# A change to a kernel

A Trainium2 kernel in raw Bass. Each change is traced through the code before it is run; then its result is given, and at the end why.

## The inputs

From the reference program:

~~~python
D_MODEL = 1024
BATCH = 1
SEQ = 256
DEPTH = 2
CHUNK = 64
MEM_LEN = 256
Q_BLOCK = 128
RMS_EPS = 1e-6
NEG_INF = -1e30
FOX_HEAD_DIM = 64
FOX_HEADS = (D_MODEL // 2) // FOX_HEAD_DIM
DIFF_QK_DIM = 64
DIFF_V_DIM = 2 * DIFF_QK_DIM
DIFF_HEADS = (D_MODEL // 2) // DIFF_V_DIM
ATTN_IN_WIDTH = 3 * FOX_HEADS * FOX_HEAD_DIM + FOX_HEADS + DIFF_HEADS * (4 * DIFF_QK_DIM + DIFF_V_DIM)
MLSTM_HEADS = 4
MLSTM_V_DIM = D_MODEL // MLSTM_HEADS
MLSTM_QK_DIM = MLSTM_V_DIM // 2
MLSTM_CONV = 4
MLSTM_IN_WIDTH = 2 * MLSTM_HEADS * MLSTM_QK_DIM + 2 * MLSTM_HEADS * MLSTM_V_DIM + 2 * MLSTM_HEADS
XATTN_HEADS = 4
XATTN_HEAD_DIM = D_MODEL // XATTN_HEADS
D_FF = 256 * math.ceil(8 * D_MODEL / 3 / 256)
FFN_CONV = 3
N_EVEN = (DEPTH + 1) // 2
N_ODD = DEPTH // 2
GRID_W = 64
CTX_LEN = 256
ROPE_BASE = 10000.0
EPS = 1e-6
MLA_HEADS = 8
MLA_NOPE = 64
MLA_ROPE = 32
MLA_QK = MLA_NOPE + MLA_ROPE
MLA_V = 64
MLA_Q_RANK = 384
MLA_KV_RANK = 256
GQA_HEADS = 8
GQA_KV_HEADS = 2
def setup_inputs(seed=0):
    out = dict(first_inputs(seed))
    for name, value in second_inputs(seed + 1).items():
        if name != "x":
            out[name + "_2"] = value
    return out
def setup_inputs(seed=0):
    import zlib
    import numpy as np
    out = dict(_drawn_inputs(seed))
    spreads = {}
    factors = {'mix_norm': 2.738,
     'xattn_norm': 8.0,
     'mem_norm': 8.0,
     'ffn_norm': 3.289,
     'diff_lk1': 8.0,
     'diff_lq2': 8.0,
     'diff_subln': 5.982,
     'mlstm_b_i': 64.0,
     'mlstm_head_norm': 8.0,
     'ffn_conv_b': 3.367,
     'final_norm': 2.994,
     'ctx_2': 3.317,
     'b_mod_2': 4.074,
     'g_norm1_2': 8.0,
     'g_norm2_2': 6.572,
     'g_cq_2': 8.0,
     'g_ckv_2': 8.0,
     'g_qn_mla_2': 8.0,
     'g_kn_mla_2': 8.0,
     'g_qn_gqa_2': 8.0,
     'g_kn_gqa_2': 8.0,
     'conv_b_2': 8.0}
    for name, (base, spread) in spreads.items():
        noise = np.random.default_rng([zlib.crc32(name.encode()), seed]).standard_normal(out[name].shape)
        drawn = base * np.exp(spread * noise) if base else spread * noise
        out[name] = __import__('jax').numpy.asarray(drawn.astype(out[name].dtype))
    for name, factor in factors.items():
        out[name] = (out[name] * factor).astype(out[name].dtype)
    return out
~~~

## The kernel

This version passes the check below. Parts that the changes do not touch are left out, as marked.

~~~python
from contextlib import ExitStack
import numpy as np
import concourse.bass as bass
from concourse import mybir
F32 = mybir.dt.float32
ALU = mybir.AluOpType
ACT = mybir.ActivationFunctionType
AX_X = mybir.AxisListType.X
P = 128
D = 1024
DK = D // P
T = 256
# ... lines 13 to 33 left out
    st.append(("foxin", cut(down_tiles(w, DK, range(8)) + down_tiles(w, DK, range(8), col=1544)
                            + wide_tiles(w, DK, 1024) + wide_tiles(w, DK, 2568))))
    st.append(("memv0", [wide_tiles(kv1, DK, D)]))
# ... lines 37 to 143 left out
    def tick(self, sem, *label):
        self.value[sem] = self.value.get(sem, 0) + 1
        assert label not in self.found, label
        self.found[label] = (sem, self.value[sem], 0)
        if self.open is not None:
            self.open.append(label)
        return self.handles[sem], 1
# ... lines 151 to 155 left out
    def of(self, *label, turn=0, back=0):
        if self.known is None:
            return self.handles["tensor_done"], 1
        sem, value, per_turn = self.known[label]
        return self.handles[sem], value + (turn - back) * per_turn if per_turn else value
# ... lines 161 to 166 left out
        self.before = dict(self.c.value)
# ... lines 168 to 180 left out
def two_blocks(nc, x_in, mem_in, ctx_in, c_in, small_in, weights_in, mod_in, out, known):
# ... lines 182 to 186 left out
    with ExitStack() as ctx:
# ... lines 188 to 195 left out
        tick, of = C.tick, C.of
        TD, SD, VD, GD = "tensor_done", "scalar_done", "vector_done", "gpsimd_done"
# ... lines 198 to 200 left out
        XN = sb("XN", [P, DK, 2 * T])
        SQ = sb("SQ", [P, DK, 2 * T])
# ... lines 203 to 216 left out
        PS = ctx.enter_context(nc.psum_tensor("PS", [P, 8, 512], F32))
# ... lines 218 to 224 left out
        MEMN = [area(10240, DK, T), XN[:, :, T:2 * T]]
        KM = [area(0, DK, T), X[:, :, T:2 * T]]
        VM = [area(2048, DK, T), SQ[:, :, T:2 * T]]
# ... lines 228 to 232 left out
        H = area(0, FM, 512)
# ... lines 234 to 251 left out
        QG = area(10240, 4, 512)
        KG = area(12288, 512)
        VG = area(12800, 4, P)
        FR = area(13312, 4, 512)
        OM = area(15360, 4, 512)
        OQ = area(17408, 4, 512)
        OF = SQ[:, 0:4, :]
        CQ = area(15360, 3, 512)
        CKV = area(16896, 2, 512)
        AB = spare[0][:, 0:2, :].rearrange("p r (l e) -> p r l e", l=2)
        Y = area(0, 8, 512)
        GT = PR
# ... lines 264 to 278 left out
        def claim(pe, bank):
            for label in lent.pop(bank, []):
                pe.wait_ge(*of(*label))
        def lend(bank, *labels):
            lent[bank] = list(labels)
        class Stream:
            slab, tile = 0, 0
        def next_tiles(pe, n=1):
            g, t = Stream.slab, Stream.tile
            if g == 0 and t == 0:
                pe.wait_ge(sems["landed_first"], 16)
            elif g == 0 and t == DK:
                pe.wait_ge(sems["landed_second"], 16)
            elif t == 0 or (g == 0 and t == 2 * DK):
                pe.wait_ge(sems[f"landed{g % 2}"], 16 * (g // 2 + 1))
            assert t + n <= len(table[g][1])
            Stream.tile += n
            return slots[g % 2][:, t * P:(t + n) * P]
        def used(mm):
            if Stream.tile == len(table[Stream.slab][1]):
                mm.then_inc(*tick(TD, "slab", Stream.slab))
# ... lines 300 to 302 left out
        def finish(mm, *label):
            s = used(mm)
            if s:
                C.found[label] = C.found[s]
            else:
                mm.then_inc(*tick(TD, *label))
        def tensor_norm(pe, s, units, first=0, end=None):
            for u, un in list(enumerate(units))[first:end]:
                bank = 6 + u % 2
                claim(pe, bank)
                last = len(un["pieces"]) - 1
                pieces = [0, last] if last else [0]
                chunks_of = lambda j: un["pieces"][j][2][:1] if j == 0 and last > 1 else un["pieces"][j][2]
                n = sum(len(chunks_of(j)) for j in pieces)
                i = 0
                for j in pieces:
                    chunks = chunks_of(j)
                    pe.wait_ge(*(of(s, "folded", u) if j == 0 and last > 1 else of(s, "sq", u, j)))
                    for chunk in chunks:
                        mm = pe.matmul(PS[0:un["parts"], bank, 0:un["n"]], un["ones"], chunk,
                                       start=i == 0, stop=i == n - 1)
                        i += 1
                mm.then_inc(*tick(TD, s, "ms", u))
                lend(bank, (s, "w", u))
        def scalar_square(act, s, units, u, j):
# ... lines 328 to 330 left out
            act.activation(sq, src, ACT.Square).then_inc(*tick(SD, s, "sq", u, j))
        def scalar_root(act, s, units, u):
# ... lines 333 to 336 left out
            act.activation(RT[0:un["parts"], u % 2, 0:un["n"]], un["pieces"][0][2][0], ACT.Sqrt)\
                .then_inc(*tick(SD, s, "rt", u))
        def scalar_shifts(act, s, units, u):
            for j, (o, _, _, shift, _) in enumerate(units[u]["outs"]):
                if shift is not None:
                    act.wait_ge(*of(s, "scaled", u, j))
                    act.activation(o, o, ACT.Identity, bias=shift).then_inc(*tick(SD, s, "out", u, j))
        def scalar_norm(act, s, units, after=()):
# ... lines 345 to 373 left out
        def vector_norm(dve, s, units, outs=True):
# ... lines 375 to 403 left out
        def norm_x(s, src, dst, gain, ready, segs, shift=None, scale=1.0, span=None):
# ... lines 405 to 412 left out
            return [dict(pieces=pieces, parts=P, ones=ones, n=n, scale=1.0 / D, eps="plain", outs=outs,
                         ready=ready, ring=2)]
        def tensor_linear(pe, s, jobs, j0=0):
            for j, job in enumerate(jobs, j0):
                claim(pe, job["bank"])
                last = len(job["groups"]) - 1
                for i, (o, terms) in enumerate(job["groups"]):
                    for k, (lhs, rhs, label) in enumerate(terms):
# ... lines 421 to 435 left out
                        mm = pe.matmul(o, l, r, start=k == 0, stop=k == len(terms) - 1,
                                       skip_group_check=True)
# ... lines 438 to 461 left out
                    op(eng).then_inc(*tick(sem, s, "read", j, r))
# ... lines 463 to 514 left out
        LATE = {u: [] for u in range(12)}
# ... lines 516 to 643 left out
        def scalar_up_seven(act, s, segs):
            n, _, centre = conv_spec(s[0], segs)
            h = n // 2
            if s[0] == "a":
                act.wait_ge(sems["loaded_c"], 16 * (int(s[1]) + 1))
                act.activation(MODC, MODC, ACT.Silu).then_inc(*tick(SD, s, "silu_c"))
            def body(i, turn, m):
# ... lines 651 to 661 left out
                for half in (1, 0):
                    if half == 0 and not start:
                        act.wait_ge(*w_of(s, "c12", i, turn))
                    act.activation(hb[:, half, :], src[half], ACT.Identity, bias=conv_col(s, m - 1, half, 3),
                                   scale=conv_col(s, m - 1, half, centre))\
                        .then_inc(*w_tick(s, SD, f"bias{half}", i, turn))
                if turn is not None or i < FM:
# ... lines 669 to 671 left out
                    act.activation(P1C[:, 0:h], PS[:, i % 2, 0:h], ACT.Copy).then_inc(*w_tick(s, SD, "p1_copied", i, turn))
                act.wait_ge(*w_of(s, "conv", i, turn))
                act.activation(hb[:, 0, :], hb[:, 0, :], ACT.Gelu_apprx_tanh if s[0] == "a" else ACT.Silu)\
                    .then_inc(*w_tick(s, SD, "act", i, turn))
# ... lines 676 to 756 left out
        def gpsimd_up_seven(pool, s, n, early=None):
# ... lines 758 to 769 left out
            def body(i, turn, m):
# ... lines 771 to 778 left out
                dst = H[:, m - 1, 0:n] if turn is None else H[:, bass.ds(m - 1, 1), 0:n]
                pool.tensor_tensor(dst, hb[:, 0, :], hb[:, 1, :], ALU.mult).then_inc(*w_tick(s, GD, "h", i, turn))
# ... lines 781 to 816 left out
        def tensor_down_seven(pe, s, pairs, n):
# ... lines 818 to 821 left out
            for p in range(pairs):
# ... lines 823 to 855 left out
                product("p3", a12, lambda k: b[1][1][:, k, :]).then_inc(*tick(TD, "slab", Stream.slab))
# ... lines 857 to 947 left out
        def tensor_attention(pe, s, units, ready=(), midway=None):
            for label in ready:
                pe.wait_ge(*of(*label))
            def scores(u):
                un = units[u]
                bank = SBANK + u % 3
                claim(pe, bank)
                for label in un.get("ready", []):
                    pe.wait_ge(*of(*label))
                if un["kind"] == "mlstm":
                    claim(pe, 7)
                    for c0, c1, lhs, rhs, a, z in un["decay"]:
                        mm = pe.matmul(PS[:, 7, c0:c1], lhs, rhs, start=a, stop=z, skip_group_check=True)
                    lend(7, (s, "decay", u))
                for c0, c1, lhs, rhs, a, z in un["scores"]:
                    mm = pe.matmul(PS[:, bank, c0:c1], lhs, rhs, start=a, stop=z, skip_group_check=True)
                mm.then_inc(*tick(TD, s, "scores", u))
                lend(bank, (s, "scores_read", u))
            def turn(u):
                un = units[u]
                bank = TBANK + u % 2
                claim(pe, bank)
# ... lines 970 to 973 left out
                lend(bank, (s, "probs_t", u))
            def values(u):
                un = units[u]
                bank = OBANK + un["out"] % 2
                if un["out_first"]:
                    claim(pe, bank)
                pe.wait_ge(*of(s, "probs_t", u))
                for r0, r1, c0, c1, v, t0, a, z in un["values"]:
                    mm = pe.matmul(PS[r0:r1, bank, c0:c1], v, PTR[:, u % 2, t0:t0 + c1 - c0],
                                   start=a, stop=z, skip_group_check=True)
                mm.then_inc(*tick(TD, s, "values", u))
                if un["out_last"]:
                    lend(bank, (s, "out", un["out"]))
# ... lines 987 to 995 left out
        def scalar_attention(act, s, units, midway=None):
            def exps(u):
# ... lines 998 to 1000 left out
                if un["kind"] == "mlstm":
                    for i, (c0, c1, _) in enumerate(un["rows"]):
                        op = act.activation(pr[:, c0:c1], pr[:, c0:c1], ACT.Exp, bias=un["bias"][i])
                    op.then_inc(*tick(SD, s, "exp", u))
# ... lines 1005 to 1012 left out
                op.then_inc(*tick(SD, s, "exp", u))
                if src is not pr:
                    C.found[(s, "scores_read", u)] = C.found[(s, "exp", u)]
            def output(u):
                un = units[u]
                if un["out_last"]:
                    act.wait_ge(*of(s, "values", u))
                    act.activation(un["dst"], un["src"](PS[:, OBANK + un["out"] % 2, :]), ACT.Copy)\
                        .then_inc(*tick(SD, s, "out", un["out"]))
# ... lines 1022 to 1094 left out
                if u >= LAG:
                    copy_t(u - LAG)
        def gpsimd_attention(pool, s, units):
            for u, un in enumerate(units):
                pool.wait_ge(*of(s, "rec2" if un["kind"] == "minus_lambda" else "rec", u))
                for i, (c0, c1, _) in enumerate(un["rows"]):
                    pr = PR[:, u % RING, c0:c1]
# ... lines 1102 to 1108 stand in the diff
                un = units[u]
                for i in range(2):
                    claim(pe, 2 * (u % 2) + i)
                for i, c0, c1, lhs, rhs, a, z in un["scores"]:
                    mm = pe.matmul(PS[:, 2 * (u % 2) + i, c0:c1], lhs, rhs, start=a, stop=z, skip_group_check=True)
                mm.then_inc(*tick(TD, s, "scores", u))
                for i in range(2):
                    lend(2 * (u % 2) + i, (s, "exp" if un["rows"][0][2] is None else "min", u))
            def turn(u):
                un = units[u]
                for i in (1, 0):
                    claim(pe, 4 + i)
                    pe.wait_ge(*of(s, "probs", u, i))
                    for a, b in un["blocks"]:
                        mm = pe.transpose(PS[:, 4 + i, b:b + P], PR[:, 2 * (u % 2) + i, a:a + P], ident)
                    mm.then_inc(*tick(TD, s, "turned", u, i))
# ... lines 1125 to 1131 stand in the diff
                    pe.wait_ge(*of(s, "probs_t", u, i))
                for i, r0, r1, c0, c1, v, t0, a, z in un["values"]:
                    mm = pe.matmul(PS[r0:r1, bank, c0:c1], v, PT[u % 2][:, i, t0:t0 + c1 - c0], start=a, stop=z,
                                   skip_group_check=True)
                mm.then_inc(*tick(TD, s, "values", u))
                if un["out_last"]:
                    lend(bank, (s, "out", un["out"]))
            for u in range(len(units) + 4):
                if u < len(units):
                    scores(u)
                if u == 1 and early:
                    early(pe)
# ... lines 1144 to 1149 stand in the diff
        def scalar_pairs(act, s, units, early=()):
            def exps(u):
                un = units[u]
                act.wait_ge(*of(s, "min", u))
                if u >= 2:
                    act.wait_ge(*of(s, "turned", u - 2, 0))
                if u >= RING:
                    act.wait_ge(*of(s, "rec", u - RING))
                src = PS if un["rows"][0][2] is None else PR
                for i in range(2):
                    for j, (c0, c1, _) in enumerate(un["rows"]):
                        r = i * len(un["rows"]) + j
                        op = act.activation(PR[:, 2 * (u % 2) + i, c0:c1], src[:, 2 * (u % 2) + i, c0:c1], ACT.Exp,
                                            bias=pair_min[:, u % RING, r:r + 1], scale=-1.0,
                                            accum_out=pair_sum[:, u % RING, r:r + 1])
                op.then_inc(*tick(SD, s, "exp", u))
            def output(u):
# ... lines 1167 to 1173 stand in the diff
                if u >= 2:
                    act.wait_ge(*of(s, "values", u - 2))
                n = P * len(units[u]["blocks"])
                act.activation(PT[u % 2][:, 1, 0:n], PS[:, 5, 0:n], ACT.Copy).then_inc(*tick(SD, s, "probs_t", u, 1))
            for u in range(len(units) + 4):
                if 2 <= u < len(units) + 2:
                    copy_t(u - 2)
                if u < len(units):
                    exps(u)
                if u < len(early):
                    early[u](act)
                if u >= 4:
                    output(u - 4)
        def vector_pairs(dve, s, units):
# ... lines 1188 to 1206 left out
            def recip(u):
# ... lines 1208 to 1218 left out
                for i in ((0, 1) if s in ("fox", "batt0", "batt1") else (1,)):
# ... lines 1220 to 1237 left out
        def gpsimd_pairs(pool, s, units):
            if s in ("fox", "batt0", "batt1"):
# ... lines 1240 to 1246 left out
        def feature_jobs(rhs, ready, n_tiles, reads, k_tiles=DK, segs=(0,), bank0=0, width=P, j0=0):
# ... lines 1248 to 1250 left out
            for j in range(n_tiles // per):
                bank = (bank0 + j) % 4
                groups = [(PS[0:width, bank, i * n:(i + 1) * n], [(width, rhs(k), ready(k)) for k in range(k_tiles)])
# ... lines 1254 to 1256 left out
        def copy_op(dst, src):
            return lambda e: e.tensor_copy(dst, src)
        def act_op(dst, src, func=ACT.Copy, **kw):
            return lambda e: e.activation(dst, src, func, **kw)
        def copies(_, bank):
            return PS[:, bank, :].rearrange("p (i t) -> p i t", i=2)
        def tensor_tokens(pe, s, lhs, token_tiles, k_tiles, halves, bank0, cols_n=512, ready=None, between=None, ring=4):
            for h in range(halves):
                base_slab, base_tile = Stream.slab, Stream.tile
                for t in range(token_tiles):
                    bank = (bank0 + t) % ring
                    claim(pe, bank)
                    Stream.slab, Stream.tile = base_slab, base_tile
                    for k in range(k_tiles):
                        if ready and h == 0 and t == 0:
                            pe.wait_ge(*of(*ready(k)))
                        if cols_n == 512:
                            r = next_tiles(pe, 4)
                        else:
                            r = next_tiles(pe, 1)
                        mm = pe.matmul(PS[:, bank, 0:cols_n], lhs(k, t), r, start=k == 0, stop=k == k_tiles - 1)
                    j = h * token_tiles + t
                    if t == token_tiles - 1:
                        finish(mm, s, "tok", j)
                    else:
                        mm.then_inc(*tick(TD, s, "tok", j))
                    lend(bank, (s, "tokread", j))
                    if between and j == 0:
                        between(pe)
                bank0 += token_tiles
        def reads_tokens(act, s, dsts, bank0, cols_n=512, ring=4):
            for j, dst in enumerate(dsts):
                act.wait_ge(*of(s, "tok", j))
                src = PS[:, (bank0 + j) % ring, 0:cols_n]
                if len(dst.shape) == 3:
                    src = src.rearrange("p (b t) -> p b t", t=T)
                act.activation(dst, src, ACT.Copy).then_inc(*tick(SD, s, "tokread", j))
        prog = {"tensor": [], "scalar": [], "vector": [], "gpsimd": []}
        def add(**parts):
            for e, f in parts.items():
                prog[e].append(f)
        def add_norm(s, units, after=()):
            add(tensor=lambda pe: tensor_norm(pe, s, units), scalar=lambda a: scalar_norm(a, s, units, after),
                vector=lambda d: vector_norm(d, s, units), gpsimd=lambda p: gpsimd_norm(p, s, units))
        def add_linear(s, jobs, j0=0):
            add(tensor=lambda pe: tensor_linear(pe, s, jobs, j0),
                scalar=lambda a: reads_linear(a, SD, "scalar", s, jobs, j0),
                vector=lambda d: reads_linear(d, VD, "vector", s, jobs, j0))
        def memory_keys(q):
            groups = [(PS[:, 5, i * T:(i + 1) * T],
                       [(P, MEMN[1][:, k, :], ("memnorm", "out", 0, DK + k)) for k in range(DK)]) for i in range(2)]
            return dict(bank=5, groups=groups, reads=[
                ("vector", copy_op(KM[1][:, 2 * q:2 * q + 2, :], copies(None, 5)))])
        def tensor_memory_values(pe, h, between=None, bank0=2):
            tensor_tokens(pe, f"memv{h}", lambda k, t: MEMN[1][:, k, t * P:(t + 1) * P], 2, DK, 1, bank0,
                          between=between, ring=8)
        def scalar_memory_values(act, h, bank0=2):
            reads_tokens(act, f"memv{h}", [VM[1][:, 4 * t + 2 * h:4 * t + 2 * h + 2, :] for t in range(2)], bank0, ring=8)
        def add_norm_within(s, units, fill_s, job):
            job["between"] = lambda pe: tensor_norm(pe, s, units)
# ... lines 1317 to 1319 left out
            add(scalar=lambda a: reads_linear(a, SD, "scalar", fill_s, [job]),
                vector=lambda d: reads_linear(d, VD, "vector", fill_s, [job]))
        def add_norm_aside(s, units, job):
            job["then"] = lambda pe: tensor_norm(pe, s, units)
            add(scalar=lambda a: scalar_norm(a, s, units), vector=lambda d: vector_norm(d, s, units),
                gpsimd=lambda p: gpsimd_norm(p, s, units))
        def add_tokens(s, lhs, token_tiles, k_tiles, halves, bank0, dsts, cols_n=512, ready=None, ring=4):
            add(tensor=lambda pe: tensor_tokens(pe, s, lhs, token_tiles, k_tiles, halves, bank0, cols_n, ready, ring=ring),
                scalar=lambda a: reads_tokens(a, s, dsts, bank0, cols_n, ring))
        def add_attention(s, units, ready=(), midway=(None, None)):
            add(tensor=lambda pe: tensor_attention(pe, s, units, ready, midway[0]),
# ... lines 1331 to 1338 stand in the diff
            n = T * len(segs)
            early = block == "b"
            add(tensor=lambda pe: tensor_up_seven(pe, s, norm, segs), scalar=lambda a: scalar_up_seven(a, s, segs),
                vector=lambda d: vector_up_seven(d, s, norm, segs),
                gpsimd=lambda p: gpsimd_up_seven(p, s, n, (lambda e: gpsimd_down_sums(e, s, 0)) if early else None))
            if block == "a":
                add(vector=lambda d: [vector_mod_tile(d, s, r, g) for r in range(5, 11) for g in range(2)])
            if aside:
# ... lines 1347 to 1365 left out
        def add_out(s, rhs, ready, k_tiles, segs, gate=None, needs=None, then=None, mod=None):
# ... lines 1367 to 1381 left out
            jobs = feature_jobs(rhs, ready or (lambda k: None), DK, reads, k_tiles=k_tiles, segs=segs)
# ... lines 1383 to 1404 left out
        def add_out_halves(s, rhs, ready, k_tiles, last, gate, norms, x_at, part=seg, seven=None):
# ... lines 1406 to 1409 left out
            def tensor(pe):
                if seven:
                    tensor_down_seven(pe, *seven)
                if not seven:
                    w = next_tiles(pe, first * k_tiles)
                    for k0 in (0, k_tiles - 4):
                        for m in range(first):
                            if k0 == 0:
                                claim(pe, bank_of(m))
                            for k in range(k0, k_tiles if k0 else k_tiles - 4):
                                if m == 0:
                                    for label in ready(k):
                                        pe.wait_ge(*of(*label))
                                a = (m * k_tiles + k) * P
                                mm = pe.matmul(PS[:, bank_of(m), 0:whole_n], w[:, a:a + P], rhs(k, slice(0, whole_n)),
                                               start=k == 0, stop=k == k_tiles - 1, skip_group_check=True)
                            if k0 == 0:
                                continue
                            if m == first - 1:
                                finish(mm, s, "job", m)
                            else:
                                mm.then_inc(*tick(TD, s, "job", m))
                            lend(bank_of(m), (s, "read", m, 0), (s, "read", m, 1))
                w = next_tiles(pe, len(last) * k_tiles)
                for g in range(2):
                    for i, m in enumerate(last):
                        claim(pe, bank_of(m))
                        for k in range(k_tiles):
                            a = (i * k_tiles + k) * P
                            mm = pe.matmul(PS[:, bank_of(m), part[g]], w[:, a:a + P], rhs(k, part[g]), start=k == 0,
                                           stop=k == k_tiles - 1, skip_group_check=True)
                            if g == 1 and (i, k) == x_at:
                                tensor_norm(pe, *n_x)
                        if g == 1 and i == len(last) - 1:
                            finish(mm, s, "half", m, g)
                        else:
                            mm.then_inc(*tick(TD, s, "half", m, g))
                        lend(bank_of(m), (s, "read", m, g))
# ... lines 1448 to 1494 left out
        def half_norms(s, gain, before, shift=None):
            return [[f"{s}{g}", norm_x(f"{s}{g}", X, XN, gain, after_out_half(before, g), [0], shift=shift, span=(g * P, P))]
                    for g in range(2)]
        def tensor_first_halves(pe, s, ready):
            w = next_tiles(pe, 4 * DK)
            for g in range(2):
                for m in range(4):
# ... lines 1502 to 1504 left out
                    for k in range(DK):
                        if m == 0:
                            pe.wait_ge(*of(*ready(k, g)))
# ... lines 1508 to 1533 left out
        def fox_units():
            units = []
            for t in range(4):
# ... lines 1537 to 1548 left out
                units.append(dict(scores=sc, rows=tri_rows("mask_causal"), blocks=TRI_BLOCKS, values=vals, out=t,
                                  out_first=True, out_last=True, dst=O1[:, t, :]))
            for h in range(4):
# ... lines 1552 to 1557 left out
                units.append(dict(scores=sc, rows=tri_rows("mask_chunk"), blocks=TRI_BLOCKS, values=vals, out=4 + h,
                                  out_first=True, out_last=True, dst=O1[:, 4 + h, :], minus_lambda=True))
            return units
        def cross_units(l):
            units = []
            for h in range(4):
# ... lines 1564 to 1568 left out
                for c in range(2):
                    for kt in range(2):
                        v = VM[l][:, 4 * kt + h, c * P:(c + 1) * P]
# ... lines 1572 to 1598 left out
        def vector_start(dve):
# ... lines 1600 to 1615 left out
            dve.tensor_scalar(tiny[:, 8:9], tiny[:, 4:5], -LAMBDA_INIT, None, ALU.add)\
                .then_inc(*tick(VD, "lambda", "ready"))
        def tensor_start(pe):
# ... lines 1619 to 1622 left out
            lend(5, ("lambda", "exps"))
        def scalar_start(act):
            act.wait_ge(sems["loaded_rest"], 16)
            act.wait_ge(*of("lambda", "sums"))
            act.activation(tiny[:, 2:4], PS[:, 5, 0:2], ACT.Exp).then_inc(*tick(SD, "lambda", "exps"))
        add(scalar=first_columns, vector=first_columns, tensor=first_columns)
        x_ready = [[] for _ in range(4)]
        prev_ready = x_ready
        for l in range(2):
            mixnorm = norm_x(f"mixnorm{l}", X, XN, lambda m, g, l=l: col(f"mix_norm{l}", m), prev_ready, [0])
            if l == 0:
# ... lines 1634 to 1637 left out
                un = dict(pieces=pieces, parts=P, ones=ones, n=T, scale=1.0 / D, eps="plain", ring=2,
                          ready=[[]] * 4,
                          outs=[(MEMN[i][:, m, :], MEM[:, m, :], col(f"mem_norm{i}", m), None, slice(0, T))
# ... lines 1641 to 1670 left out
                add_tokens("memkv0", lambda k, t: MEMN[0][:, k, t * P:(t + 1) * P], 2, DK, 2, 0,
                           [VM[0][:, 4 * t + 2 * h:4 * t + 2 * h + 2, :] for h in range(2) for t in range(2)])
# ... lines 1673 to 1676 left out
            ready = at_out(s, DK)
            xn = lambda k: XN[:, k, 0:T]
            if l == 0:
                fw = sm("fox_w").rearrange("p (k h) -> p k h", k=DK)
                gates = dict(bank=4, groups=[(PS[0:8, 4, 0:T], [(fw[:, k, :], xn(k), ready(k)) for k in range(DK)])],
# ... lines 1682 to 1684 left out
                add_log_sigmoid("fox", add, C, tick, of, rows, 8, 3, ("foxgate", "read", 0, 0), eps_col)
                def vector_fox_sum(dve):
                    dve.tensor_tensor_scan(rows[0:8, 0, :], select_ones(rows), rows[0:8, 3, :], 0.0, ALU.mult,
                                           ALU.add).then_inc(*tick(VD, "fox", "F"))
                def select_ones(_):
                    a = cols["ones"][0]
                    return small[0:8, a:a + T]
                add(vector=vector_fox_sum)
                def fox_reads(j, bank):
                    src = copies(None, bank)
                    kind, t = (j // 2) % 2, 2 * (j % 2) + 4 * (j // 4)
                    if kind == 0:
                        return [("scalar", act_op(Q1[:, t:t + 2, :], src, scale=-0.125))]
                    return [("vector", copy_op(K1[:, t:t + 2, :], src))]
# ... lines 1699 to 1716 stand in the diff
                lw = sm("lstm_w").rearrange("p (k h) -> p k h", k=DK)
                def tensor_lstm_gates(pe, lw=lw):
                    claim(pe, 4)
                    for k in range(DK):
                        pe.wait_ge(*of("mixnorm1", "out", 0, k))
                        for i in range(2):
                            mm = pe.matmul(PS[32 * i:32 * i + 4, 4, 0:T], lw[:, k, 4 * i:4 * i + 4], xn(k), start=k == 0,
                                           stop=k == DK - 1, skip_group_check=True)
                    mm.then_inc(*tick(TD, "lstmgate"))
                    lend(4, ("lstmgate", "read", 0, 1))
# ... lines 1727 to 1750 left out
                def scalar_lstm_rows(act):
                    act.wait_ge(*of("lstm", "minus_m"))
                    act.activation(rows[0:4, 7, :], rows[0:4, 6, :], ACT.Exp).then_inc(*tick(SD, "lstm", "floor"))
                def tensor_lstm_rows(pe):
                    claim(pe, 5)
# ... lines 1756 to 1762 left out
                    lend(5, ("lstm", "columns_read"))
# ... lines 1764 to 1768 left out
                def lstm_reads(j, bank):
                    out_ = []
                    for i in range(2):
                        m = 2 * j + i
                        dst = SQ[:, m, 0:T]
                        out_.append(("scalar", act_op(dst, PS[:, bank, i * T:(i + 1) * T], ACT.Copy,
# ... lines 1775 to 1790 left out
                def tensor_qk(pe, jobs=jobs):
                    tensor_linear(pe, "lstmqk", jobs)
                    for j in range(4):
                        lend(j, ("lstmconv", 0, 2 * j + 1))
                    tensor_lstm_rows(pe)
                def scalar_silu(act):
                    for m in range(0, 8, 2):
                        act.wait_ge(*of("lstmconv", 0, m + 1))
                        dst = (Q1 if m < 4 else K1)[:, m % 4:m % 4 + 2, :]
                        act.activation(dst, SQ[:, m:m + 2, 0:T], ACT.Silu).then_inc(*tick(SD, "lstmsilu", m))
# ... lines 1801 to 1805 left out
                add(tensor=tensor_qk, scalar=lambda a, jobs=jobs: reads_linear(a, SD, "scalar", "lstmqk", jobs),
# ... lines 1807 to 1810 left out
                def gain_op(j, i):
                    def op(act):
                        act.wait_ge(*of("lstmog", "read", j, 0))
                        o = OG[:, 2 * j + i, :]
                        return act.activation(o, o, ACT.Copy, scale=col("head_norm", 2 * j + i))
# ... lines 1816 to 1819 left out
                add_attention("lstmatt", lstm_units(), [("lstm", "columns_read"), ("lstmsilu", 6), ("lstmq", 2),
                                                        ("lstmin", "tokread", 3)],
                              midway=(lambda pe: tensor_memory_values(pe, 1, bank0=3),
                                      lambda a: scalar_memory_values(a, 1, bank0=3)))
                un = [dict(pieces=[(O1[:, 2 * h:2 * h + 2, :], SQ[:, 2 * h:2 * h + 2, 0:T],
                                    [SQ[:, 2 * h, 0:T], SQ[:, 2 * h + 1, 0:T]])], parts=P, ones=ones, n=T,
                           scale=1.0 / 256, eps="plain", ring=4, spare=Q1[:, 4 + h, :],
                           ready=[[("lstmatt", "out", h)]],
# ... lines 1828 to 1838 left out
                keys["between"] = lambda pe, un=un: tensor_norm(pe, "headnorm", un, 2)
# ... lines 1840 to 1862 left out
            else:
# ... lines 1864 to 1866 left out
                add(tensor=tensor_xq, scalar=lambda a, q_jobs=q_jobs: reads_linear(a, SD, "scalar", "xq1", q_jobs))
# ... lines 1868 to 1889 left out
        for l in range(2):
# ... lines 1891 to 1941 left out
            if l == 0:
                def q_reads(j, bank):
                    dst = CQ[:, j, :] if j < 3 else QG[:, j - 3, :] if j < 7 else FR[:, j - 7, :]
# ... lines 1945 to 1947 left out
            else:
                jobs = []
                for j in range(6):
# ... lines 1951 to 1955 left out
                    dst = CQ[:, t0:t0 + n, 0:T] if t0 < 3 else QG[:, t0 - 3:t0 - 3 + n, 0:T] if t0 < 7 else \
# ... lines 1957 to 1968 left out
            def tensor_rot(pe, name, ap, rot, bank, ready, ro=ro):
                claim(pe, bank)
                pe.wait_ge(*of(*ready))
# ... lines 1972 to 2003 left out
            def scalar_squares_early(act, l=l, hn=hn, nq=nq, gqa_job=gqa_job):
                act.wait_ge(*of(f"kv{l}", "read", 3, 0))
                act.activation(SQ_KG, KG, ACT.Square).then_inc(*tick(SD, hn, "sq", "KG"))
                for i in range(2):
                    act.wait_ge(*of(f"q{l}", "read", gqa_job[2 * i + 1], 0))
                    act.activation(SQ_GQ[i][:, :, 0:nq], QG[:, 2 * i:2 * i + 2, 0:nq], ACT.Square)\
                        .then_inc(*tick(SD, hn, "sq", "QG", i))
# ... lines 2011 to 2034 left out
            def scalar_low(act, s=s, nq=nq, hn=hn, q_dst=q_dst, q_sq=q_sq):
                for m in range(4):
                    if m % 2:
                        act.wait_ge(*of(s, "k", m))
                        act.activation(KN[:, m, :], PS[:, m, :], ACT.Copy).then_inc(*tick(SD, s, "kread", m))
                reads_tokens(act, s, [VA[:, t, :] for t in range(4)], 0)
                for m in range(4):
                    act.wait_ge(*of(s, "kread", m))
                    act.activation(SQ_KN[m], KN[:, m, :], ACT.Square).then_inc(*tick(SD, hn, "sq", "KN", m))
                for h in range(6):
                    act.wait_ge(*of(s, "qread", h))
                    act.activation(q_sq[h], q_dst[h], ACT.Square).then_inc(*tick(SD, hn, "sq", "Q", h))
# ... lines 2047 to 2086 left out
            def scalar_stat(act, hn=hn):
                act.wait_ge(*of(hn, "w"))
                act.activation(RST, WST, ACT.Sqrt).then_inc(*tick(SD, hn, "rt"))
# ... lines 2090 to 2134 left out
            def vector_out(dve, name, t, hn=hn, ro=ro, tiles=tiles, bank_of=bank_of):
                g, dst, src, n, _, _, gain, _ = tiles[name, t]
# ... lines 2137 to 2147 left out
            def tensor_four(pe, u, s4=s4, fu=fu, four_ready=four_ready):
                    if u < len(fu):
# ... lines 2150 to 2153 left out
                        for lt in range(2):
                            mm = pe.matmul(PS[:, bank, lt * T:(lt + 1) * T],
                                           FR[:, g4, g * T + lt * P:g * T + (lt + 1) * P], dd, start=True, stop=True,
                                           skip_group_check=True)
# ... lines 2158 to 2169 left out
            def scalar_four(act, u, s4=s4, fu=fu):
                if u < len(fu):
# ... lines 2172 to 2174 left out
                    act.activation(AB[:, u % 2, :, :], PS[:, 4 + u % 2, :].rearrange("p (l e) -> p l e", l=2),
                                   ACT.Copy).then_inc(*tick(SD, s4, "ab", u))
                if 1 <= u <= len(fu):
                    g, g4 = fu[u - 1]
                    act.wait_ge(*of(s4, "b", u - 1))
                    act.activation(OF[:, g4, seg[g]], PS[:, 6 + (u - 1) % 2, 0:T], ACT.Copy)\
                        .then_inc(*tick(SD, s4, "out", u - 1))
            lead = 4 if l == 0 else 3
            def tensor_heads(pe, l=l, fu=fu, order=order, tiles=tiles, bank_of=bank_of, stat=tensor_stat, hn=hn,
# ... lines 2184 to 2189 left out
                for o in order:
                    if o[0] == "S":
                        spread(pe, *o[1:])
                    elif o[0] == "R":
                        _, dst, _, _, _, _, _, rope = tiles[o[1:]]
# ... lines 2195 to 2230 left out
            for fam in range(2):
                for t in range(4):
# ... lines 2233 to 2240 left out
                    for g in segs:
                        dst = (OM if fam == 0 else OQ)[:, t, seg[g]]
# ... lines 2243 to 2278 left out
            def gate_whole(pe, i, s=s, nq=nq, slot_of=merge_slot):
                slot, _, _ = slot_of(0)
                claim(pe, i)
                for k in range(DK):
                    a = (i * DK + (k % 2) * 4 + k // 2) * P
                    mm = pe.matmul(PS[:, i, 0:nq], slot[:, a:a + P], XN[:, k, 0:nq], start=k == 0, stop=k == DK - 1,
                                   skip_group_check=True)
# ... lines 2286 to 2348 left out
            def scalar_merge(act, s=s, l=l, nq=nq, hq=hq, n_units=len(units)):
                act.wait_ge(*of(f"batt{l}", "turned", n_units - 1, 0))
                def sigmoid(j, src):
                    if j >= 4:
                        act.wait_ge(*of(s, "sum" if steps[j // 2 - 2][1] else "gated", j - 4))
                    act.activation(GT[:, j % 4, 0:nq], src, ACT.Sigmoid).then_inc(*tick(SD, s, "sig", j))
# ... lines 2355 to 2357 left out
                for u in range(1, len(steps)):
                    if l == 0 and u == 2:
                        act.wait_ge(sems["loaded_c"], 16 * 3)
                        act.activation(LATEC, LATEC, ACT.Silu).then_inc(*tick(SD, "late_silu"))
# ... lines 2362 to 2364 left out
                    act.activation(P1C[:, 0:hq], PS[:, BA, 0:hq], ACT.Copy).then_inc(*tick(SD, s, "p1_copied", u))
# ... lines 2366 to 2369 left out
            def vector_merge(dve, s=s, l=l, nq=nq, hq=hq, fu=fu, n_units=len(units), slot_of=merge_slot,
# ... lines 2371 to 2381 left out
                for u, (t, b) in enumerate(steps):
                    if u:
# ... lines 2384 to 2400 left out
                        late = LATE[u] if l == 0 else []
# ... lines 2402 to 2415 left out
                    for i in range(2):
# ... lines 2417 to 2419 left out
                        dst = Y[:, 2 * t + i, 0:nq] if b == 0 else GT[:, j % 4, 0:nq]
# ... lines 2421 to 2488 left out
        def _(sp):
# ... lines 2490 to 2515 left out
            while g < len(table):
# ... lines 2517 to 2570 left out
                if 4 <= v <= 12:
                    for q in range(len(LATE[v - 1]) and LATE[v - 1][0] + 2, min(LATE[v - 1][-1] + 3, MOD_TILES)):
                        sp.wait_ge(*of("late", q - 2))
# ... lines 2574 to 2584 left out
def add_log_sigmoid(s, add, C, tick, of, rows, n, r, ready, eps_col):
    def vector_part(dve):
        dve.wait_ge(*of(*ready))
# ... lines 2588 to 2600 left out
    add(vector=vector_part, scalar=scalar_part)
# ... lines 2602 to 2753 left out
~~~

## The check

Each version is built for the chip and then run in the instruction-level simulator with its race detector on. The run must end, and the outputs must be finite and agree with the reference within bounds. A version can fail by a data race, a semaphore race, a deadlock, NaN or inf, wrong values, a read of memory that it has not written, or a refusal by the build. The simulator fills memory that was never written with NaN and refuses most reads of bytes that still belong to an earlier tile.

## Change 1, to the kernel above

~~~diff
--- before.py
+++ after.py
@@ -1102,7 +1102,9 @@
                     op = pool.tensor_scalar(pr, pr, st_rec[:, u % RING, i:i + 1], None, ALU.mult)
                 op.then_inc(*tick(GD, s, "probs", u))
         PT = [PTR, RT]
-        def tensor_pairs(pe, s, units, ready, early=None, late=None):
+        def out_bank(s, un):
+            return 6 if s == "fox" else 6 + un["out"] % 2
+        def tensor_pairs(pe, s, units, ready, early=None, late=None, fill=None):
             for label in ready:
                 pe.wait_ge(*of(*label))
             def scores(u):
@@ -1125,7 +1127,7 @@
                     lend(4 + i, (s, "probs_t", u, i))
             def values(u):
                 un = units[u]
-                bank = 6 + un["out"] % 2
+                bank = out_bank(s, un)
                 if un["out_first"]:
                     claim(pe, bank)
                 for i in range(2):
@@ -1144,6 +1146,8 @@
                 if u >= 4:
                     values(u - 4)
                 if 2 <= u < len(units) + 2:
+                    if fill:
+                        fill(pe, u - 2)
                     turn(u - 2)
                 if u == len(units) and late:
                     late(pe)
@@ -1167,7 +1171,7 @@
                 un = units[u]
                 if un["out_last"]:
                     act.wait_ge(*of(s, "values", u))
-                    act.activation(un["dst"], PS[:, 6 + un["out"] % 2, 0:T], ACT.Copy)\
+                    act.activation(un["dst"], PS[:, out_bank(s, un), 0:T], ACT.Copy)\
                         .then_inc(*tick(SD, s, "out", un["out"]))
             def copy_t(u):
                 act.wait_ge(*of(s, "turned", u, 1))
@@ -1331,8 +1335,8 @@
                 scalar=lambda a: scalar_attention(a, s, units, midway[1]),
                 vector=lambda d: vector_attention(d, s, units),
                 gpsimd=lambda p: gpsimd_attention(p, s, units))
-        def add_pairs(s, units, ready=(), early=(None, ()), late=None):
-            add(tensor=lambda pe: tensor_pairs(pe, s, units, ready, early[0], late),
+        def add_pairs(s, units, ready=(), early=(None, ()), late=None, fill=None):
+            add(tensor=lambda pe: tensor_pairs(pe, s, units, ready, early[0], late, fill),
                 scalar=lambda a: scalar_pairs(a, s, units, early[1]),
                 vector=lambda d: vector_pairs(d, s, units), gpsimd=lambda p: gpsimd_pairs(p, s, units))
         def add_ffn(s, block, segs, norm, gate=None, aside=None, halves=None):
@@ -1699,18 +1703,41 @@
                 add_linear("foxin", feature_jobs(xn, lambda k: None, 16, fox_reads))
                 add_tokens("foxin", lambda k, t: XN[:, k, t * P:(t + 1) * P], 2, DK, 2, 0,
                            [V1[:, t, h * 512:(h + 1) * 512] for h in range(2) for t in range(2)])
+                def tensor_memv_first(pe, k):
+                    if k == 0:
+                        claim(pe, 7)
+                    mm = pe.matmul(PS[:, 7, :], MEMN[1][:, k, 0:P], next_tiles(pe, 4), start=k == 0, stop=k == DK - 1,
+                                   skip_group_check=True)
+                    if k == DK - 1:
+                        mm.then_inc(*tick(TD, "memv0", "tok", 0))
+                        lend(7, ("memv0", "tokread", 0))
+                        Stream.tile = 0
+                def tensor_memv_second(pe, between):
+                    claim(pe, 3)
+                    for k in range(DK):
+                        mm = pe.matmul(PS[:, 3, :], MEMN[1][:, k, P:T], next_tiles(pe, 4), start=k == 0, stop=k == DK - 1)
+                        if k == DK // 2 - 1:
+                            between(pe)
+                    finish(mm, "memv0", "tok", 1)
+                    lend(3, ("memv0", "tokread", 1))
+                def scalar_memv(act, t, bank):
+                    act.wait_ge(*of("memv0", "tok", t))
+                    act.activation(VM[1][:, 4 * t:4 * t + 2, :], PS[:, bank, :].rearrange("p (b t) -> p b t", t=T), ACT.Copy)\
+                        .then_inc(*tick(SD, "memv0", "tokread", t))
                 add_pairs("fox", fox_units(), [("fox", "F"), ("lambda", "ready"), ("foxin", "read", 5, 0),
-                                               ("foxin", "read", 7, 0), ("foxin", "tokread", 3)])
+                                               ("foxin", "read", 7, 0), ("foxin", "tokread", 3)],
+                          fill=tensor_memv_first)
+                add(scalar=lambda a: scalar_memv(a, 0, 7))
                 un = [dict(pieces=[(O1[:, 4 + h, :], SQ[:, h, 0:T], [SQ[:, h, 0:T]])], parts=P, ones=ones, n=T,
                            scale=SUBLN_SCALE / P, eps="subln", ring=4, spare=OG[:, h, :], ready=[[("fox", "out", 4 + h)]],
                            outs=[(O1[:, 4 + h, :], O1[:, 4 + h, :], col("subln"), None, slice(0, T))])
                       for h in range(4)]
                 def tensor_subln(pe, un=un):
                     tensor_norm(pe, "subln", un, 0, 3)
-                    tensor_memory_values(pe, 0, between=lambda pe: tensor_norm(pe, "subln", un, 3))
+                    tensor_memv_second(pe, lambda pe: tensor_norm(pe, "subln", un, 3))
                 add(tensor=tensor_subln, scalar=lambda a, un=un: scalar_norm(a, "subln", un),
                     vector=lambda d, un=un: vector_norm(d, "subln", un))
-                add(scalar=lambda a: scalar_memory_values(a, 0))
+                add(scalar=lambda a: scalar_memv(a, 1, 3))
                 add_out("mixout0", lambda k: O1[:, k, :],
                         lambda k: ("fox", "out", 3) if k < 4 else ("subln", "out", k - 4, 0), DK, [0])
             else:
~~~

### Trace

1. The hunks in order.
- Hunk 1 adds `out_bank`: bank 6 for every "fox" unit, `6 + out % 2` otherwise; `tensor_pairs` gains `fill`.
- Hunk 2: `values` uses `out_bank`.
- Hunk 3: `fill(pe, u - 2)` runs before `turn(u - 2)`.
- Hunk 4: the scalar `output` reads `out_bank`.
- Hunk 5: `add_pairs` passes `fill` on.
- Hunk 6: "memv0" is split. Token tile 0 goes to bank 7 inside the "fox" loop, one k per trip. Token tile 1 goes to bank 3 in `tensor_subln`. Two scalar copies write `VM[1]`, which is `SQ[:, :, T:2 * T]`. Labels "tok" and "tokread" 0 and 1 are kept.

2. Trip count. `fox_units` makes 4 + 4 = 8 units. The loop is `range(12)`; `fill` runs for u = 2..9, so k = 0..7 = DK − 1. `start` falls on u = 2, `stop` on u = 9. `PS[:, 7, :]` is 512 fp32, one bank; `MEMN[1][:, k, 0:P]` is a 128 × 128 SBUF operand; `next_tiles(pe, 4)` gives 512 columns. All are legal for TensorE.

3. The weight stream. The stage list puts `("memv0", [wide_tiles(kv1, DK, D)])` straight after "foxin", as one slab. Eight trips of 4 tiles use 32. The old `tensor_tokens` call (2 token tiles, DK, 1 half) also used 32 and rewound once, so the slab holds 32. At k = 0, `t == 0` waits on `landed{g % 2}`. At k = 7, `Stream.tile = 0` rewinds without `used`, so no "slab" tick frees the slot early. `tensor_memv_second` walks 0..32 again and `finish` ticks "slab" on its last matmul and aliases ("memv0", "tok", 1) to it. Does the earlier landing wait block? That slab's slot was held by slab g − 2, released during "foxin", before u = 2. The sync program's other waits (lines 2490–2584) are left out, as are the slab advance lines 300–302.

4. Is `MEMN[1]` written before the earlier read? It is `XN[:, :, T:2 * T]`, an output of "memnorm". No wait on ("memnorm", "out", 0, DK + k) stands in `tensor_memv_first`. `memory_keys` carries that wait, but its call sites for layer 0 are left out. A printed chain exists for the engines involved: `tensor_pairs` waits for ("fox", "F") on VectorE and ("foxin", "tokread", 3) on ScalarE, both added after the memory norm's `outs`. A GpSimd share of that norm is not printed, so this part stays open.

5. Bank 6 for all "fox" outputs. `values(v)` does `claim(pe, 6)` and then `lend(6, ("fox", "out", v))`. So `values(v)` at PE trip v + 4 waits for `output(v − 1)`, at the end of scalar trip v + 3. Is there a cycle? Scalar trip v + 3 holds `copy_t(v + 1)`, needing `turned(v + 1)` (PE trip v + 3) and `values(v − 1)` (PE trip v + 3), then `exps(v + 3)`, needing `scores(v + 3)` (PE trip v + 3), then `output(v − 1)`. For v = 1: PE trip 5 waits for scalar trip 4, which needs only PE trip 4. For v = 4: trip 8 waits for scalar trip 7. For v = 7: trip 11 waits for scalar trip 10, which needs `values(6)` from PE trip 10. Every dependency points backward, and write and read of bank 6 alternate under semaphores.

6. Bank 7 accumulation across the loop. The Trainium skill, "PSUM — Partial Sum Buffer", states that a first matmul clears the written-bits of its own bank only. Between u = 2 and u = 9 the scores use banks 0–3, the transposes 4–5, the values 6. No other matmul opens bank 7, so the eight terms add up. `claim(pe, 7)` at k = 0 covers an earlier lender.

7. Bank 7 afterwards, and a possible cycle. `tensor_norm("subln", un, 0, 3)` uses banks 6, 7, 6. Unit 0 claims bank 6: ("fox", "out", 7). Unit 1 claims bank 7: ("memv0", "tokread", 0). That label is ticked by `scalar_memv(a, 0, 7)`, queued after `scalar_pairs` and before `scalar_norm("subln")`; it needs only "tok" 0 from PE trip 9. The wait is satisfiable.

8. Bank 3 with `between` in the middle. `claim(pe, 3)` pops ("fox", "min", 7), lent by `scores(7)`. After k = 3, `tensor_norm("subln", un, 3)` writes bank 6 + 3 % 2 = 7, claims ("subln", "w", 1) and waits ("subln", "sq", 3, 0). Bank 3's bits are untouched. Neither wait needs "tok" 1, since `scalar_memv(a, 1, 3)` follows `scalar_norm` on ScalarE. The variable `mm` in the outer function still names the k = 7 matmul at `finish`.

9. Destinations. `VM[1][:, 4t:4t + 2, :]` equals the old `4 * t + 2 * h` with h = 0: chunks 0:2 and 4:6. The source rearranges to [128, 2, 256]. Tile 1 keeps its place and bank ((2 + 1) % 8 = 3). Tile 0's copy moves ahead of `scalar_norm("subln")`.

10. Does the moved copy meet another user of `SQ[:, 0:2, 256:512]`? The "subln" squares use `SQ[:, h, 0:T]`, columns 0..255, disjoint. The earlier user of the upper columns may be the "memnorm" squares, whose pieces (1634–1637) are left out. The copy waits on "tok" 0, a matmul completion, and the Trainium skill, "TensorE: Matmul & The Clock Gate", states that matmuls end in program order, so any earlier PE read is finished. GpSimd folds precede the "ms" matmul that waited on "folded". Later readers of `VM[1]` (`cross_units(1)`) come after bank 7's claim of "tokread" 0 on PE.

11. Semaphore counts. "tok" 0 is now ticked on TD mid-loop, between `values(5)` and `turned(7, 1)`. `tick` numbers labels in trace order, all TD increments come from matmuls in that order, and `of` looks values up by label. Each of the four "memv0" labels is set once, so the `assert label not in self.found` holds. The k = 7 matmul carries one `then_inc`.

12. Removed waits. The old tile 0 did `claim(pe, 2)` and lent bank 2. Now `lent[2]` keeps ("fox", "min", 7) from `scores(7)` until the next claim, in "mixout0". No reader of bank 2 remains after that label. ScalarE's read of bank 7 against VectorE: the vector read for "subln" unit 1 follows its "ms" matmul, which follows "tokread" 0.

13. Weighing. No printed line gives a race, a cycle or a wrong index. The riskiest new access is the reuse of bank 7: written mid-attention, read by ScalarE, then rewritten by "subln" unit 1. It is closed by `lend(7, ("memv0", "tokread", 0))` and `claim(pe, bank)` in `tensor_norm`. What stays open lies in omitted lines: the `MEMN[1]` readiness and the sync program's landing condition. The version is expected to pass.

Verdict before the run: it passes the check (chance of passing: 85 in 100).

### Result

The version passed the check. It also gave the right result on a Trainium2 chip.

## Why change 1 passed

A near version deadlocked:

~~~text
DeadlockException: Deadlock detected!
simulate(): machine quiescent with 10 timeline(s) still parked — deadlock:
  Core 0: PE waits for ACT, ACT waits for DVE, DVE waits for PE.
  The program has branches, so an instruction said to be still to come may never run.
  Core 0: PE is stuck at I-607 (EventSemaphore, just before kernel.py:322): scalar_done (Sem101) is 53 and must be >= 58. ACT I-8386 (Activation, kernel.py:337) would add 1, but ACT is stuck at it; 651 more instructions would add to it.
[cut]
~~~

From that version to this one:

~~~diff
--- before.py
+++ after.py
@@ -1721,12 +1721,12 @@
                     finish(mm, "memv0", "tok", 1)
                     lend(3, ("memv0", "tokread", 1))
-                def scalar_memv(act):
-                    for t, bank in enumerate((7, 3)):
-                        act.wait_ge(*of("memv0", "tok", t))
-                        act.activation(VM[1][:, 4 * t:4 * t + 2, :], PS[:, bank, :].rearrange("p (b t) -> p b t", t=T), ACT.Copy)\
-                            .then_inc(*tick(SD, "memv0", "tokread", t))
+                def scalar_memv(act, t, bank):
+                    act.wait_ge(*of("memv0", "tok", t))
+                    act.activation(VM[1][:, 4 * t:4 * t + 2, :], PS[:, bank, :].rearrange("p (b t) -> p b t", t=T), ACT.Copy)\
+                        .then_inc(*tick(SD, "memv0", "tokread", t))
                 add_pairs("fox", fox_units(), [("fox", "F"), ("lambda", "ready"), ("foxin", "read", 5, 0),
                                                ("foxin", "read", 7, 0), ("foxin", "tokread", 3)],
                           fill=tensor_memv_first)
+                add(scalar=lambda a: scalar_memv(a, 0, 7))
                 un = [dict(pieces=[(O1[:, 4 + h, :], SQ[:, h, 0:T], [SQ[:, h, 0:T]])], parts=P, ones=ones, n=T,
                            scale=SUBLN_SCALE / P, eps="subln", ring=4, spare=OG[:, h, :], ready=[[("fox", "out", 4 + h)]],
@@ -1738,5 +1738,5 @@
                 add(tensor=tensor_subln, scalar=lambda a, un=un: scalar_norm(a, "subln", un),
                     vector=lambda d, un=un: vector_norm(d, "subln", un))
-                add(scalar=scalar_memv)
+                add(scalar=lambda a: scalar_memv(a, 1, 3))
                 add_out("mixout0", lambda k: O1[:, k, :],
                         lambda k: ("fox", "out", 3) if k < 4 else ("subln", "out", k - 4, 0), DK, [0])
~~~

Bank 7 was the weak place. `lend(7, ("memv0", "tokread", 0))` makes the next PE user of the bank wait for ScalarE's copy. That user is "subln" unit 1, since `bank = 6 + u % 2` gives 7 and `tensor_norm` calls `claim(pe, bank)`. The rule comes from the code, with ScalarE's queue strict FIFO in the Trainium skill, "PSUM — Partial Sum Buffer": the copy that frees a bank must stand ahead of any ScalarE work that needs the bank's next matmul.

`add(scalar=lambda a: scalar_memv(a, 0, 7))` does this. It stands before `scalar_norm(a, "subln", un)` and needs only ("memv0", "tok", 0), ticked at k = 7 in PE trip 9.

The near version queued both copies by `add(scalar=scalar_memv)`, behind `scalar_norm`. The message fits: PE is stuck at I-607, a wait just before a matmul of `tensor_norm`, with `scalar_done` at 53 and 58 needed. ACT is stuck at I-8386 in `scalar_root`, waiting for DVE, and DVE waits for PE. The message names no labels; 58 is likely "tokread" 0, and DVE likely waits for ("subln", "ms", 1), the tick behind that claim. Before the change tile 0 used bank 2, so no "subln" claim waited on this copy. The near version on a chip: not run, a hang is expected.

The trace in hindsight. Step 7 decided it: it found the claim of bank 7 on ("memv0", "tokread", 0) and checked that `scalar_memv(a, 0, 7)` is queued ahead of `scalar_norm`, the very order the near version lacked. Step 11 holds on a recount: u = 9 gives `values(5)`, then k = 7, then `turn(7)`. Steps 3, 4 and 10 rested on left-out lines (sync program, slab advance, "memnorm" readiness and squares), and step 8 on the omitted `scalar_root` and `vector_norm` waits. The pass with the race detector and the right result on the chip settle those doubts for this version.

To carry over. When a matmul group moves to a PSUM bank that a later stage claims, find where the read that frees the bank sits in its engine's queue. Check that nothing ahead of it there depends on the later stage's matmul into that bank.
